# A change to a kernel

A Trainium2 kernel in raw Bass. Each change is traced through the code before it is run; then its result is given, and at the end why.

## The inputs

From the reference program:

~~~python
D_MODEL = 2048
BATCH = 1
SEQ = 128
DEPTH = 1
DEC_BATCH = 1
DEC_SEQ = 256
PAST_LEN = 128
GRID_W = 64
HEAD_DIM = 128
D_MIX = D_MODEL
D_ATTN = D_MIX // 2
D_CONV = D_MIX - D_ATTN
N_HEADS = D_ATTN // HEAD_DIM
N_KV_HEADS = 2
GQA_GROUP = N_HEADS // N_KV_HEADS
D_KV = N_KV_HEADS * HEAD_DIM
CONV_WIDTH = 3
N_EXPERTS = 16
EC_CAPACITY_FACTOR = 2
D_FF_EXPERT = D_MODEL // 2
Q_BLOCK = 128
ROPE_THETA = 10000.0
RMS_EPS = 1e-6
D_IN_PROJ = D_ATTN + 2 * D_KV + 3 * D_CONV
N_MOD = 6
kernel_name = "hybrid_attn_shortconv_ec_moe_dit_step"
_drawn_inputs = setup_inputs
def setup_inputs(seed: int = 0) -> dict:
    key = jax.random.key(seed)
    ks = jax.random.split(key, 24)
    f32 = jnp.float32
    nrm = lambda k, shape, s: jax.random.normal(k, shape, f32) * s
    d_in_s = D_MODEL ** -0.5
    return {
        "x_prompt": nrm(ks[0], (BATCH, SEQ, D_MODEL), 1.0),
        "x_sample": nrm(ks[1], (DEC_BATCH, DEC_SEQ, D_MODEL), 1.0),
        "cache_k": nrm(ks[2], (DEC_BATCH, DEPTH, PAST_LEN, N_KV_HEADS, HEAD_DIM), 1.0),
        "cache_v": nrm(ks[3], (DEC_BATCH, DEPTH, PAST_LEN, N_KV_HEADS, HEAD_DIM), 1.0),
        "c": nrm(ks[4], (DEC_BATCH, D_MODEL), 1.0),
        "c_ctx": nrm(ks[5], (D_MODEL,), 1.0),
        "w_ada": nrm(ks[6], (DEPTH, D_MODEL, N_MOD * D_MODEL), 0.5 * d_in_s),
        "b_ada": nrm(ks[7], (DEPTH, N_MOD * D_MODEL), 0.02),
        "g_norm1": 1.0 + nrm(ks[8], (DEPTH, D_MODEL), 0.02),
        "w_in": nrm(ks[9], (DEPTH, D_MODEL, D_IN_PROJ), d_in_s),
        "g_q": 1.0 + nrm(ks[10], (DEPTH, HEAD_DIM), 0.02),
        "g_k": 1.0 + nrm(ks[11], (DEPTH, HEAD_DIM), 0.02),
        "conv_w": nrm(ks[12], (DEPTH, CONV_WIDTH, D_CONV), CONV_WIDTH ** -0.5),
        "g_attn_out": 1.0 + nrm(ks[13], (DEPTH, D_ATTN), 0.02),
        "g_conv_out": 1.0 + nrm(ks[14], (DEPTH, D_CONV), 0.02),
        "w_out": nrm(ks[15], (DEPTH, D_MIX, D_MODEL), D_MIX ** -0.5),
        "g_norm2": 1.0 + nrm(ks[16], (DEPTH, D_MODEL), 0.02),
        "w_router": nrm(ks[17], (DEPTH, D_MODEL, N_EXPERTS), d_in_s),
        "w_gate": nrm(ks[18], (DEPTH, N_EXPERTS, D_MODEL, D_FF_EXPERT), d_in_s),
        "w_up": nrm(ks[19], (DEPTH, N_EXPERTS, D_MODEL, D_FF_EXPERT), d_in_s),
        "w_down": nrm(ks[20], (DEPTH, N_EXPERTS, D_FF_EXPERT, D_MODEL), D_FF_EXPERT ** -0.5),
    }
def setup_inputs(seed=0):
    import zlib
    import numpy as np
    out = dict(_drawn_inputs(seed))
    spreads = {}
    factors = {'g_norm1': 2.997, 'g_q': 8.0, 'g_attn_out': 8.0, 'g_conv_out': 8.0, 'g_norm2': 8.0}
    for name, (base, spread) in spreads.items():
        noise = np.random.default_rng([zlib.crc32(name.encode()), seed]).standard_normal(out[name].shape)
        drawn = base * np.exp(spread * noise) if base else spread * noise
        out[name] = __import__('jax').numpy.asarray(drawn.astype(out[name].dtype))
    for name, factor in factors.items():
        out[name] = (out[name] * factor).astype(out[name].dtype)
    return out
~~~

## The kernel

This version passes the check below. Parts that the changes do not touch are left out, as marked.

~~~python
from contextlib import ExitStack
import numpy as np
import concourse.bass as bass
from concourse import mybir
F32 = mybir.dt.float32
F32R = mybir.dt.float32r
ALU = mybir.AluOpType
ACT = mybir.ActivationFunctionType
AX_X = mybir.AxisListType.X
P = 128
D = 2048
KC = D // P
T_CTX, T_LAT = 128, 256
T = T_CTX + T_LAT
NT = T // P
HD = 128
NH, NKV = 8, 2
GROUP = NH // NKV
D_ATTN = NH * HD
D_CONV = D - D_ATTN
AC = D_ATTN // P
CCH = D_CONV // P
D_KV = NKV * HD
N_MOD = 6
NE = 16
FF = D // 2
FC = FF // P
CAP_CTX, CAP_LAT = 2 * T_CTX // NE, 2 * T_LAT // NE
CAP = CAP_CTX + CAP_LAT
PAIRS = NE // 2
ES = 64
# ... lines 32 to 35 left out
SCALE = HD ** -0.5
SLOT = 4096
BLK = 512
UC = 256
UNIT = 8 * UC
RAW = 3
# ... lines 42 to 54 stand in the diff
PER_PAIR = 2 * len(MATS)
RING = 8
WIDE = RING // 2
# ... lines 58 to 65 stand in the diff
    with ExitStack() as ctx:
        def sb(name, shape):
            return ctx.enter_context(nc.sbuf_tensor(name, shape, F32))
        def sem(name):
            return ctx.enter_context(nc.semaphore(name))
# ... lines 71 to 73 left out
        ring = sb("ring", [P, RING, SLOT])
        res = sb("res", [P, KC * T])
        hid_at = here()
        hid = sb("hid", [P, KC * T])
# ... lines 78 to 94 left out
        xT = res[:, :].rearrange("p (k t) -> p k t", k=KC)
        hT = hid[:, :].rearrange("p (k t) -> p k t", k=KC)
        mixT = mix[:, :].rearrange("p (k t) -> p k t", k=KC)
        x_rows = mix[:, :].rearrange("p (n d) -> p n d", n=NT)
        h2_rows = x_rows
# ... lines 100 to 130 left out
        ssum = [late[:, 2 * T:3 * T], late[:, 3 * T:4 * T]]
# ... lines 132 to 146 stand in the diff
        ones = early[:, 32 * KC + KC * NE:32 * KC + KC * NE + P]
        rope = early[:, 32 * KC + KC * NE + P:]
# ... lines 149 to 151 left out
        wr_gain3 = [w.rearrange("p (k e) -> p k e", k=KC) for w in wr_gain]
        shift_prod = mod_rows[0][:, 0:KC * NE]
        shift_sum = mod_rows[0][:, KC * NE:KC * NE + NT * NE].rearrange("p (t e) -> p t e", t=NT)
        vecT = sb("vecT", [P, V_ALL])
        biasT = sb("biasT", [P, N_MOD * KC])
# ... lines 157 to 164 stand in the diff
            assert moe_at[0] <= KC * T
            return hid[:, moe_at[0] - n:moe_at[0]]
# ... lines 167 to 174 stand in the diff
        x_in = [sem(f"x_in{n}") for n in range(NT)]
# ... lines 176 to 178 left out
        hi_ready, lo_ready, unit_used = sem("hi_ready"), sem("lo_ready"), sem("unit_used")
        h_hi, h_parts_ready = sem("h_hi"), sem("h_parts_ready")
        normed, mix_hi, mix_pool = sem("normed"), sem("mix_hi"), sem("mix_pool")
        ada_landed = [sem("ada_landed0"), sem("ada_landed1")]
# ... lines 183 to 193 stand in the diff
        conv_acc, conv_out = sem("conv_acc"), sem("conv_out")
# ... lines 195 to 198 left out
        csq_ready, csq_added = sem("csq_ready"), sem("csq_added")
# ... lines 200 to 211 stand in the diff
        last_turned, last_out = sem("last_turned"), sem("last_out")
# ... lines 213 to 223 left out
        U_QKV = 2 * o_b // UC
        U_CONV = 2 * 3 * D_CONV // UC
        U_OUT = 2 * D // UC
        U_ALL = U_QKV + U_CONV + U_OUT
        OUT_UNITS = [(0, 0), (1, 0), (0, 1), (1, 1)] + [(b, half) for b in range(2, U_OUT // 2) for half in range(2)]
# ... lines 229 to 234 left out
            def link(self, ins):
                self.n += 1
                ins.then_inc(self.s, 1)
                self.eng.wait_ge(self.s, self.n)
        block = ctx.enter_context(nc.Block())
        @block.sync
        def _(sp):
# ... lines 242 to 251 left out
            def unit_load(u, src, half, col, more=0):
                if u >= RAW:
                    sp.wait_ge(lo_ready, more + (u - RAW + 1))
                elif u == RAW - 1:
                    sp.wait_ge(w_used, N_ADA1 - 2)
                elif u == 0:
# ... lines 258 to 268 stand in the diff
                what, e = MATS[q // 2]
                part, slot = q % 2, WIDE_AT[q % WIDE]
                if what == "d":
                    src = down_rows[bass.ds(pair * 2 * FF + e * FF + part * BLK, BLK), :].rearrange("(p j) n -> p j n", j=4)
                else:
                    src = (gate_rows if what == "g" else up_rows)[bass.ds(pair * 2 * D + e * D + part * 1024, 1024), :]\
                        .rearrange("(p k) n -> p k n", k=8)
                rows = src.shape[1]
                dst = ring[:, slot:slot + 2, :].rearrange("p s n -> p (s n)").rearrange("p (k n) -> p k n", k=rows)
                lo, hi = (0, rows) if sub is None else (sub * rows // 2, (sub + 1) * rows // 2)
                sp.dma_start(dst[:, lo:hi, :], src[:, lo:hi, :]).then_inc(moe_landed[q % WIDE], 16)
            def last_down_load(q, sub):
                e, part, slot = MATS[q // 2][1], q % 2 * 2 + sub, WIDE_AT[q % WIDE] + sub
                for half in range(2):
                    first = (PAIRS - 1) * 2 * FF + e * FF + half * BLK
                    src = down_rows[first:first + BLK, part * BLK:(part + 1) * BLK].rearrange("(p j) n -> p j n", j=4)
                    dst = ring[:, slot, half * 4 * BLK:(half + 1) * 4 * BLK].rearrange("p (j n) -> p j n", j=4)
                    sp.dma_start(dst, src).then_inc(last_landed[part], 16)
            sp.wait_ge(unit_used, U_QKV + U_CONV)
            for slot in FIRST_LOADS:
                if slot == 7:
# ... lines 290 to 304 stand in the diff
            for j, used in ((0, 1), (1, 2)):
                sp.wait_ge(moe_used, LAST + used)
                expert_load(PAIRS - 1, j + WIDE)
            for j, used in ((2, 3), (3, 4)):
                sp.wait_ge(moe_used, LAST + used)
# ... lines 310 to 325 left out
        def _(pool):
# ... lines 327 to 329 left out
            def ada_load(m, k, j):
                pool.wait_ge(ada_free, k + (KC * (m - 2) + 1))
                pool.dma_start(ada_buf[j], ada_rows[bass.ds(k * P, P), m * D:(m + 1) * D]).then_inc(ada_landed[j], 16)
            for m in range(2, N_MOD):
                with pool.Fori(0, KC // 2 if m < N_MOD - 1 else KC // 2 - 1) as i:
                    for j in range(2):
                        ada_load(m, 2 * i + j, j)
# ... lines 337 to 354 stand in the diff
                return nc.tensor.matmul(out, lhsT, rhs, start=start, stop=stop, skip_group_check=True)
            pe.wait_ge(small_in, 16 * 11)
            nc.tensor.transpose(bank[1][:, 0:V_ALL], vec_rows, ident[0:V_ALL, 0:V_ALL])
            nc.tensor.transpose(bank[2][:, 0:N_MOD * KC], bias_rows, ident[0:N_MOD * KC, 0:N_MOD * KC]).then_inc(vec_turned, 1)
            def turn_groups(groups, src, banks, done, free):
                for g in groups:
                    free(g)
                    for j in range(4):
                        last = nc.tensor.transpose(banks[g % len(banks)][:, j * P:(j + 1) * P], src(g, j), ident[:, :])
                    last.then_inc(done, 1)
# ... lines 365 to 392 left out
            def event(n):
                m, k = 2 + n // (KC + 1), n % (KC + 1)
                if k < KC:
                    t = KC * (m - 2) + k
                    if k == 0 and m > 2:
                        pe.wait_ge(mod_read, m)
                    pe.wait_ge(ada_landed[t % 2], 16 * (t // 2 + 1))
                    ada(bank[0], k, ada_buf[t % 2], k == 0).then_inc(ada_free, 1)
                else:
                    pe.wait_ge(mod_rows_out, m + 1)
                    turn_mod(bank[0], mod_rows[0])
# ... lines 404 to 477 left out
            def half_chunk(u, j, half, values, ready=None, out=None):
                out = out or 1 + j
                for kk in range(8):
                    k = 8 * half + kk
                    if ready:
                        ready(k)
                    for wp, hh in THREE:
                        last = mm(bank[out][:, 0:T], weights_tile(u, kk, j, wp), values(hh, k),
                                  k == 0 and wp + hh == 0, k == KC - 1 and wp == 1)
                return last
# ... lines 488 to 521 left out
            for n in range(4):
# ... lines 523 to 525 left out
                for j in range(2):
# ... lines 527 to 529 left out
                    if j == 1:
                        last.then_inc(unit_used, 1)
                    elif half:
                        last.then_inc(out_acc, 1)
# ... lines 534 to 597 stand in the diff
                    k = 4 * q + kk
# ... lines 599 to 634 left out
            def turn_act(i, e):
                pe.wait_ge(act_ready, 2 * i + (e + 1))
                for j in range(4):
                    last = nc.tensor.transpose(bank[4][:, j * P:(j + 1) * P], act[:, j * P:(j + 1) * P], ident[:, :])
# ... lines 639 to 646 stand in the diff
                    part, slot = q % 2, WIDE_AT[q % WIDE]
# ... lines 648 to 655 stand in the diff
                        pe.wait_ge(act_ready, 2 * i + e)
# ... lines 657 to 663 stand in the diff
                            pe.wait_ge(y_out, 2 * i + e)
                        turn_act(i, e)
                    if last_pair and what == "d":
                        for sub in range(2):
# ... lines 668 to 670 left out
                            down_block(slot + sub, e, block, out).then_inc(moe_used, 1)
                            if e == 1:
                                if block:
# ... lines 674 to 680 stand in the diff
                        for sub in range(2):
                            if first and q < 2:
                                for quarter in ([0, 1], [2], [3], [])[2 * q + sub]:
                                    gather_quarter(quarter)
# ... lines 685 to 692 stand in the diff
                            pe.wait_ge(y_out, 2 * i)
                        else:
                            pe.wait_ge(mod_read, N_MOD)
# ... lines 696 to 727 left out
        def _(act_e):
            a = act_e
            def copy(out, in_):
# ... lines 731 to 737 stand in the diff
            a.dma_start(vec_rows[V_TAP:V_ALL, :], conv_w[0].rearrange("w (k p) -> (w k) p", p=P)).then_inc(small_in, 16)
            a.dma_start(bias_rows, b_ada[0].rearrange("(k p) -> k p", p=P)).then_inc(small_in, 16)
# ... lines 740 to 768 left out
            for k in range(1, KC, 2):
# ... lines 770 to 776 left out
                copy(hp[:, 0, k, :], xhatT[:, k, :]).then_inc(h_hi, 1)
# ... lines 778 to 780 left out
# ... lines 781 to 786 stand in the diff
# ... lines 787 to 869 left out
            def sq2_chunk(c):
# ... lines 871 to 873 left out
                nc.scalar.activation(sq2[c % 2], xT[:, c, :], ACT.Square).then_inc(sq2_ready, 1)
            for s in range(1, U_OUT + 1):
                if 1 < s < U_OUT - 1:
# ... lines 877 to 907 stand in the diff
# ... lines 908 to 916 left out
            def round_of(i, first=False, last_pair=False):
                silu(i, 0, first)
                for e in range(2):
                    a.wait_ge(give_turned, 2 * i + (e + 1))
                    copy(giveT[e], bank[2 + e][:, 0:T]).then_inc(giveT_ready, 1)
# ... lines 922 to 934 stand in the diff
            round_of(PAIRS - 1, last_pair=True)
            for q in range(4):
                a.wait_ge(moe_used, LAST + 13 + q)
# ... lines 938 to 945 left out
        def _(v):
# ... lines 947 to 957 left out
            for k in range(KC):
                v.wait_ge(sq_ready, k + 1)
                if k == 0:
                    copy(ssum1, sq1[0]).then_inc(sq_added, 1)
                else:
# ... lines 963 to 973 stand in the diff
            for k in range(KC):
                last = tt(xhatT[:, k, :], xT[:, k, :], ssum1, ALU.mult)
# ... lines 976 to 1041 left out
            def after_events(lo, hi):
                for n in range(lo, min(hi, EVENTS_FRONT)):
# ... lines 1044 to 1049 stand in the diff
            for u in range(U_QKV):
# ... lines 1051 to 1163 left out
            def sq2_add(c):
                v.wait_ge(sq2_ready, c + 1)
                if c:
                    v.wait_ge(sq2_added, c)
                tt(ssum2, ssum2, sq2[c % 2], ALU.add).then_inc(sq2_added, 1)
# ... lines 1169 to 1174 stand in the diff
                    ch.link(tt(shift_prod.rearrange("p (k e) -> p k e", k=KC), wr,
                               mod3[:, 3 * KC:4 * KC, n:n + 1].to_broadcast([P, KC, NE]), ALU.mult))
                    ch.link(nc.vector.tensor_reduce(shift_sum[:, n, :], shift_prod.rearrange("p (k e) -> p e k", k=KC), AX_X, ALU.add))
                copy(shift_sum[:, 2, :], shift_sum[:, 1, :]).then_inc(router_ready, 1)
            for s in range(1, U_OUT + 1):
# ... lines 1180 to 1187 left out
                for c in DRAINED[s - 1]:
                    if c < KC - 2:
# ... lines 1190 to 1243 stand in the diff
                tt(give[:, :, 0:2 * ES].rearrange("p t (e s) -> p t e s", e=2), by_tile,
# ... lines 1245 to 1254 stand in the diff
                               ALU.mult, ALU.add)
                last.then_inc(added, 1)
            def round_of(i, first=False, last_pair=False):
                for e in range(2):
# ... lines 1259 to 1262 left out
                    if e == 0:
                        if not first:
                            for k in range(KC):
                                v.wait_ge(sent, 16 * i + (k - 15))
                                add(k, 4 + k % 4)
                        if not last_pair:
# ... lines 1269 to 1283 stand in the diff
                round_of(i)
# ... lines 1285 to 1289 left out
def constants():
    out = np.zeros((P, C_ALL), np.float32)
    out[:, C_ID:C_ID + P] = np.eye(P, dtype=np.float32)
    half = HD // 2
# ... lines 1294 to 1297 left out
    for n in range(T_LAT // P):
        rows = ang[n * P:(n + 1) * P]
# ... lines 1300 to 1306 stand in the diff
_OUTS = [(1, T_CTX, D), (1, T_LAT, D), (1, 1, T_CTX, NKV, HD), (1, 1, T_CTX, NKV, HD)]
# ... lines 1308 to 1321 left out
~~~

## The check

Each version is built for the chip and then run in the instruction-level simulator with its race detector on. The run must end, and the outputs must be finite and agree with the reference within bounds. A version can fail by a data race, a semaphore race, a deadlock, NaN or inf, wrong values, a read of memory that it has not written, or a refusal by the build. The simulator fills memory that was never written with NaN and refuses most reads of bytes that still belong to an earlier tile.

## Change 1, to the kernel above

~~~diff
--- before.py
+++ after.py
@@ -42,13 +42,11 @@
 PARTS = 2
 BANK = 512
 COLS = [(0, T_CTX), (T_CTX, T)]
-EXP_AFTER = 5
-H2_POOL = [k for k in range(KC) if k % 3 == 2]
-H2_ACT = [k for k in range(KC) if k % 3 != 2]
 EVENTS = 4 * (KC + 1)
-EVENTS_FRONT = EVENTS - 5
+EVENTS_FRONT = EVENTS - 4
 C_ID, C_ROPE, C_IOTA = 0, P, P + 256
-C_ALL = C_IOTA + ES
+C_OFF = C_IOTA + ES
+C_ALL = C_OFF + 1
 V_C, V_CTX, V_G1, V_G2, V_GA, V_GC, V_TAP = 0, 16, 32, 48, 64, 72, 80
 V_ALL = V_TAP + 3 * CCH
 MATS = [("g", 0), ("u", 0), ("g", 1), ("d", 0), ("u", 1), ("d", 1)]
@@ -58,8 +56,9 @@
 LAST = PER_PAIR * (PAIRS - 1)
 FIRST_BANKS = [1, 2, 5, 6]
 LAST_BANKS = [2, 3, 0, 1]
-WIDE_AT = [4, 6, 2, 0]
-FIRST_LOADS = [4, 5, 6, 0, 2, 3, 7, 1]
+WIDE_AT = [4, 0, 2, 6]
+FIRST_LOADS = [4, 5, 6, 0, 1, 2, 3, 7]
+HALF_FIRST = WIDE
 def build(nc, x_prompt, x_sample, cache_k, cache_v, c, c_ctx, w_ada, b_ada, g_norm1, w_in, g_q, g_k, conv_w,
           g_attn_out, g_conv_out, w_out, g_norm2, w_router, w_gate, w_up, w_down, consts,
           y_prompt, y_sample, state_k, state_v):
@@ -132,15 +131,9 @@
         mod_rows = [late[:, 4 * T:4 * T + BANK], kv_flat[:, 0:BANK]]
         ada_buf = [ring[:, 7, 0:D], ring[:, 7, D:2 * D]]
         sq2, ssum2 = sq, ssum[0]
-        rt = ring[:, 1, :]
-        rstd2 = rt[:, 0:T]
-        affT, work, mask, rank = (rt[0:NE, n * T:(n + 1) * T] for n in (1, 2, 3, 4))
-        lg = rt[:, 5 * T:5 * T + NT * NE].rearrange("p (n e) -> p n e", n=NT)
-        r_small = rt[:, 5 * T + 64:5 * T + 64 + 16]
-        lg_parts = rt[:, 6 * T:7 * T]
-        top8 = rt[0:NE, 5 * T + 96:5 * T + 96 + 8]
         ident = sb("ident", [P, P])
-        iota = sb("iota", [P, ES])
+        iota_off = sb("iota", [P, ES + 1])
+        iota, rank_off = iota_off[:, 0:ES], iota_off[:, ES:ES + 1]
         early = sb("early", [P, 32 * KC + KC * NE + P + 256])
         cond = early[:, 0:32 * KC].rearrange("p (k n) -> p k n", k=KC)
         wr = early[:, 32 * KC:32 * KC + KC * NE].rearrange("p (k e) -> p k e", k=KC)
@@ -157,8 +150,8 @@
         mod3 = sb("mod", [P, N_MOD * KC, 2])
         gain = sb("gain", [P, 2, KC, 2])
         stat = sb("stat", [P, 32])
-        slotP = sb("slotP", [P, 6 * PAIRS])
-        affP = sb("affP", [P, 6 * PAIRS])
+        perm_raw = sb("perm_raw", [P, 4 * KC]).rearrange("p (m n k) -> p m n k", m=2, n=2)
+        perm_vec = sb("perm_vec", [P, 3 * KC]).rearrange("p (m k) -> p m k", m=3)
         moe_at = [0]
         def moe_piece(n):
             moe_at[0] += n
@@ -167,8 +160,20 @@
         xs = moe_piece(KC * PW).rearrange("p (k s) -> p k s", k=KC)
         act = moe_piece(BANK)
         actT = moe_piece(BANK)
+        rt_at = moe_at[0]
         y_sb = [moe_piece(2 * BANK), moe_piece(2 * BANK)]
         giveT = [moe_piece(T), moe_piece(T)]
+        slotP, affP = moe_piece(6 * PAIRS), moe_piece(6 * PAIRS)
+        rt = hid[:, rt_at:rt_at + 4 * BANK]
+        lg_parts = rt[:, 0:T]
+        RT = 64
+        aff2 = rt[:, T:T + 2 * RT].rearrange("p (h e) -> p h e", h=2)
+        work, mask, rank = (rt[0:RT, T + 2 * RT + n * T_LAT:T + 2 * RT + (n + 1) * T_LAT] for n in range(3))
+        small_at = T + 2 * RT + 3 * T_LAT
+        lg = rt[:, small_at:small_at + NT * NE].rearrange("p (n e) -> p n e", n=NT)
+        r_small = rt[:, small_at + 64:small_at + 80]
+        top8 = rt[0:RT, small_at + 96:small_at + 104]
+        rstd2 = stat[:, 20:20 + NT]
         psum = ctx.enter_context(nc.psum_tensor("psum", [P, 8, BANK], F32))
         bank = [psum[:, i, :] for i in range(8)]
         small_in, cache_in, wr_in = sem("small_in"), sem("cache_in"), sem("wr_in")
@@ -183,11 +188,11 @@
         ada_free = sem("ada_free")
         moe_landed = [sem(f"moe_landed{n}") for n in range(WIDE)]
         last_landed = [sem(f"last_landed{n}") for n in range(4)]
-        moe_used = sem("moe_used")
+        moe_used, half_used = sem("moe_used"), sem("half_used")
         vec_turned, vec_ready, cond_ready = sem("vec_turned"), sem("vec_ready"), sem("cond_ready")
         x_turned, x_out_dve, x_out_act = sem("x_turned"), sem("x_out_dve"), sem("x_out_act")
         sq_ready, sq_added, sums_done = sem("sq_ready"), sem("sq_added"), sem("sums_done")
-        var_ready, std_ready = sem("var_ready"), sem("std_ready")
+        var_ready, std_ready, inv_ready = sem("var_ready"), sem("std_ready"), sem("inv_ready")
         gains_ready, mod_rows_out, mod_turned, mod_read = sem("gains_ready"), sem("mod_rows_out"), sem("mod_turned"), sem("mod_read")
         h_dve, h_act = sem("h_dve"), sem("h_act")
         qkv_acc, qkv_out = sem("qkv_acc"), sem("qkv_out")
@@ -200,12 +205,12 @@
         mix_ready = sem("mix_ready")
         out_acc, x1_ready = sem("out_acc"), sem("x1_ready")
         sq2_ready, sq2_added = sem("sq2_ready"), sem("sq2_added")
-        h2n_ready, h2_act, h2n_pool, h2_pool = sem("h2n_ready"), sem("h2_act"), sem("h2n_pool"), sem("h2_pool")
+        vecs_in, perm_moved, perm_ready, padded = sem("vecs_in"), sem("perm_moved"), sem("perm_ready"), sem("padded")
         router_ready = sem("router_ready")
         logits_done, logits_out, logits_turned, shifted, exp2_done, aff_ready = sem("logits_done"), sem("logits_out"), sem("logits_turned"), sem("shifted"), sem("exp2_done"), sem("aff_ready")
         aff_turned, rank_ready, rank_turned, routed = sem("aff_turned"), sem("rank_ready"), sem("rank_turned"), sem("routed")
         rows_turned, rows_out = sem("rows_turned"), sem("rows_out")
-        pick_ready, gathered, xs_dve, xs_act = sem("pick_ready"), sem("gathered"), sem("xs_dve"), sem("xs_act")
+        pick_ready, gathered, xs_ready, xs_scaled = sem("pick_ready"), sem("gathered"), sem("xs_ready"), sem("xs_scaled")
         give_ready, give_turned, giveT_ready = sem("give_ready"), sem("give_turned"), sem("giveT_ready")
         sil_ready, act_ready, act_turned, actT_ready = sem("sil_ready"), sem("act_ready"), sem("act_turned"), sem("actT_ready")
         y_out, y_last, sent, added = sem("y_out"), sem("y_last"), sem("sent"), sem("added")
@@ -258,11 +263,23 @@
                     sp.wait_ge(w_used, N_ADA1 - 3)
                 sp.dma_start(raw_unit(u).rearrange("p (k n) -> p k n", n=UC), src[:, 8 * half:8 * half + 8, bass.ds(col, UC)])\
                     .then_inc(raw_landed[u % RAW], 16)
+            def perm_move(m):
+                sp.wait_ge(mod_rows_out, m + 1)
+                for j in range(4):
+                    for n in range(2):
+                        sp.dma_start(perm_raw[64 * (j % 2):64 * (j % 2) + 64, m - 3, n, 8 * (j // 2):8 * (j // 2) + 8],
+                                     mod_rows[0][32 * j + n:32 * j + n + 1, :]).then_inc(perm_moved, 16)
             for u in range(U_QKV):
                 unit_load(u, in_rows, u % 2, u // 2 * UC)
-            with sp.Fori(0, D_CONV // UC) as i:
+            def conv_loads(i):
                 for j in range(6):
                     unit_load(U_QKV + j, in_rows, j % 2, i * UC + (o_u, o_c, o_b)[j // 2], 6 * i)
+            with sp.Fori(0, 2) as i:
+                conv_loads(i)
+            perm_move(3)
+            with sp.Fori(2, D_CONV // UC) as i:
+                conv_loads(i)
+            perm_move(4)
             for j, (b, half) in enumerate(OUT_UNITS):
                 unit_load(U_QKV + U_CONV + j, out_rows, half, b * UC)
             def expert_load(pair, q, sub=None):
@@ -290,15 +307,22 @@
                     sp.wait_ge(ada_free, 2 + 64)
                 if slot == 0:
                     sp.wait_ge(lo_ready, U_ALL)
+                if slot == 1:
+                    sp.wait_ge(unit_used, U_ALL - 1)
                 if slot == 2:
                     sp.wait_ge(unit_used, U_ALL)
                 if slot == 3:
-                    sp.wait_ge(logits_done, 1)
-                if slot == 1:
-                    sp.wait_ge(routed, 1)
-                    sp.wait_ge(h2_pool, len(H2_POOL))
+                    sp.wait_ge(sums_done, 4)
                 expert_load(0, WIDE_AT.index(slot // 2 * 2), slot % 2)
-            with sp.Fori(0, PAIRS - 1) as i:
+            for j in range(HALF_FIRST):
+                sp.wait_ge(half_used, j + 1)
+                expert_load(0, j + WIDE, 0)
+                sp.wait_ge(moe_used, j + 1)
+                expert_load(0, j + WIDE, 1)
+            for j in range(HALF_FIRST, PER_PAIR):
+                sp.wait_ge(moe_used, j + 1)
+                expert_load((j + WIDE) // PER_PAIR, (j + WIDE) % PER_PAIR)
+            with sp.Fori(1, PAIRS - 1) as i:
                 for j in range(PER_PAIR):
                     sp.wait_ge(moe_used, PER_PAIR * i + (j + 1))
                     expert_load(i + (j + WIDE) // PER_PAIR, (j + WIDE) % PER_PAIR)
@@ -337,18 +361,10 @@
             for k in range(LO_EARLY):
                 pool.wait_ge(mix_hi, k + 1)
                 nc.gpsimd.tensor_tensor(ap[:, 1, k, :], mixT[:, k, :], ap[:, 0, k, :].bitcast(F32), ALU.subtract).then_inc(mix_pool, 1)
-            pool.wait_ge(gains_ready, 2)
-            pool.wait_ge(h2n_ready, 1)
-            for n, k in enumerate(H2_POOL):
-                nc.gpsimd.tensor_tensor(hT[:, k, :], xT[:, k, :], rstd2, ALU.mult).then_inc(h2n_pool, 1)
-                pool.wait_ge(h2n_pool, n + 1)
-                for c_n, (lo, hi) in enumerate(COLS):
-                    last = nc.gpsimd.tensor_scalar(hT[:, k, lo:hi], hT[:, k, lo:hi], gain[:, 1, k, c_n:c_n + 1],
-                                                   mod3[:, 3 * KC + k, c_n:c_n + 1], ALU.mult, ALU.add)
-                last.then_inc(h2_pool, 1)
-                if n == 0:
-                    for j in range(2):
-                        ada_load(N_MOD - 1, KC - 2 + j, j)
+            for j in range(2):
+                ada_load(N_MOD - 1, KC - 2 + j, j)
+            pool.wait_ge(unit_used, U_ALL - 1)
+            nc.gpsimd.memset(aff2, -1.0).then_inc(padded, 1)
         @block.tensor
         def _(pe):
             def mm(out, lhsT, rhs, start, stop):
@@ -534,64 +550,64 @@
                     if n == 0 and j == 0:
                         pe.wait_ge(csq_added, CCH)
                         mm(bank[4][:, 0:T], ones, ssum[1], True, True).then_inc(sums_done, 1)
-            def out_block(b, more):
-                for half in range(2):
-                    u = U_QKV + U_CONV + 2 * b + half
-                    pe.wait_ge(lo_ready, 2 * more + (u + 1))
-                    for j in range(2):
-                        if half == 0:
-                            pe.wait_ge(x1_ready, 2 * more + (2 * b + j - 1))
-                        last = half_chunk(u, j, half, mixed)
-                        if j == 1:
-                            last.then_inc(unit_used, 1)
-                        elif half:
-                            last.then_inc(out_acc, 1)
-            with pe.Fori(0, 3) as i:
-                out_block(2, 2 * i)
-                out_block(3, 2 * i)
+            def out_half(b, half):
+                u = U_QKV + U_CONV + 2 * b + half
+                pe.wait_ge(lo_ready, u + 1)
+                for j in range(2):
+                    if half == 0:
+                        pe.wait_ge(x1_ready, 2 * b + j - 1)
+                    last = half_chunk(u, j, half, mixed)
+                    if j == 1:
+                        last.then_inc(unit_used, 1)
+                    elif half:
+                        last.then_inc(out_acc, 1)
+            def router(chunks):
+                for k in chunks:
+                    j = 32 * (k % 4)
+                    pe.wait_ge(x1_ready, k + 1)
+                    for n, (lo, hi) in enumerate(COLS):
+                        last = mm(bank[5 + n][j:j + NE, lo:hi], wr_gain3[n][:, k, :], xT[:, k, lo:hi], k < 4, k >= KC - 4)
+                return last
+            for b in range(2, U_OUT // 2):
+                out_half(b, 0)
+                if b == 6:
+                    pe.wait_ge(router_ready, 1)
+                    mm(bank[4][:, 0:NT * NE], ones, shift_sum.rearrange("p t e -> p (t e)"), True, True)
+                    router(range(0, 10))
+                if b == 7:
+                    router(range(10, 13))
+                out_half(b, 1)
+            event(EVENTS_FRONT)
+            router(range(13, KC)).then_inc(logits_done, 1)
             pe.wait_ge(sq2_added, KC - 2)
-            mm(bank[3][:, 0:T], ones, ssum2, True, False)
-            pe.wait_ge(sq2_ready, KC - 1)
-            mm(bank[3][:, 0:T], ones, sq2[0], False, False)
             pe.wait_ge(sq2_ready, KC)
-            mm(bank[3][:, 0:T], ones, sq2[1], False, True).then_inc(sums_done, 1)
-            pe.wait_ge(router_ready, 1)
-            mm(bank[2][:, 0:NT * NE], ones, shift_sum.rearrange("p t e -> p (t e)"), True, True)
-            for k in range(KC):
-                j = 32 * (k % 4)
-                for n, (lo, hi) in enumerate(COLS):
-                    out = bank[4 if n else 2][j:j + NE, lo + P:hi + P]
-                    last = mm(out, wr_gain3[n][:, k, :], xT[:, k, lo:hi], k < 4, k >= KC - 4)
-            last.then_inc(logits_done, 1)
-            event(EVENTS_FRONT)
-            event(EVENTS_FRONT + 1)
+            for t in range(NT):
+                for n, squares in enumerate((ssum2, sq2[0], sq2[1])):
+                    last = mm(bank[4][:, 64 + t:65 + t], squares[:, t * P:(t + 1) * P], ones[:, 0:1], n == 0, n == 2)
+            last.then_inc(sums_done, 1)
+            rows_banks = [bank[7], bank[1], bank[2], bank[5]]
             def rows_free(g):
-                k = g // NT * 4 + 3
-                if g % NT == 0:
-                    pe.wait_ge(h2_act, sum(n <= k for n in H2_ACT))
-                    pe.wait_ge(h2_pool, sum(n <= k for n in H2_POOL))
                 if g >= 4:
                     pe.wait_ge(rows_out, g - 3)
             def rows_src(g, j):
-                return hT[:, g // NT * 4 + j, g % NT * P:(g % NT + 1) * P]
-            rows_banks = [bank[5], bank[6], bank[7], bank[1]]
-            pe.wait_ge(logits_out, 1)
+                return xT[:, g // NT * 4 + j, g % NT * P:(g % NT + 1) * P]
+            turn_groups(range(3), rows_src, rows_banks, rows_turned, rows_free)
+            pe.wait_ge(logits_out, 2)
             for t in range(NT):
                 last = nc.tensor.transpose(bank[3][:, t * P:(t + 1) * P], lg_parts[:, t * P:(t + 1) * P], ident[:, :])
             last.then_inc(logits_turned, 1)
-            turn_groups(range(3), rows_src, rows_banks, rows_turned, rows_free)
+            turn_groups(range(3, 5), rows_src, rows_banks, rows_turned, rows_free)
+            event(EVENTS_FRONT + 1)
             pe.wait_ge(aff_ready, 1)
-            for t in range(NT):
-                last = nc.tensor.transpose(bank[3][0:NE, t * P:(t + 1) * P], lg[:, t, :], ident[:, :])
+            for h in range(2):
+                last = nc.tensor.transpose(bank[3][0:RT, h * P:(h + 1) * P], aff2[:, h, :], ident[:, :])
             last.then_inc(aff_turned, 1)
-            turn_groups(range(3, 6), rows_src, rows_banks, rows_turned, rows_free)
+            turn_groups(range(5, 9), rows_src, rows_banks, rows_turned, rows_free)
             event(EVENTS_FRONT + 2)
-            turn_groups(range(6, 9), rows_src, rows_banks, rows_turned, rows_free)
-            event(EVENTS_FRONT + 3)
             turn_groups(range(9, 12), rows_src, rows_banks, rows_turned, rows_free)
             pe.wait_ge(rank_ready, 1)
-            for t in range(NT):
-                last = nc.tensor.transpose(bank[4][:, t * NE:(t + 1) * NE], rank[:, t * P:(t + 1) * P], ident[0:NE, 0:NE])
+            for h in range(2):
+                last = nc.tensor.transpose(bank[4][:, P + h * RT:P + (h + 1) * RT], rank[:, h * P:(h + 1) * P], ident[0:RT, 0:RT])
             last.then_inc(rank_turned, 1)
             def gather_quarter(q):
                 for kk in range(4):
@@ -639,8 +655,8 @@
                 last.then_inc(act_turned, 1)
                 pe.wait_ge(giveT_ready, 2 * i + 2)
                 pe.wait_ge(actT_ready, 2 * i + (e + 1))
-            def landed(i, q):
-                pe.wait_ge(moe_landed[q % WIDE], 48 * i + 16 * (q // WIDE + 2))
+            def landed(i, q, first):
+                pe.wait_ge(moe_landed[q % WIDE], 48 * i + (32 if first and q < WIDE else 16 * (q // WIDE + 3)))
             def round_of(i, first=False, last_pair=False):
                 for q in range(PER_PAIR):
                     what, e = MATS[q // 2]
@@ -648,8 +664,7 @@
                     start = first and e == 0
                     if part == 0 and what == "g":
                         if e == 0 and not first:
-                            pe.wait_ge(xs_dve, 2 * i + 2)
-                            pe.wait_ge(xs_act, 2 * i + 2)
+                            pe.wait_ge(xs_ready, 4 * i + 4)
                         if not start:
                             pe.wait_ge(sil_ready, 2 * i + e)
                     if part == 0 and what == "u" and not start:
@@ -657,7 +672,7 @@
                     if part == 0 and what == "d":
                         if e == 1 and not last_pair:
                             gather(i + 1)
-                            pe.wait_ge(xs_act, 2 * i + 3)
+                            pe.wait_ge(xs_ready, 4 * i + 5)
                         if not first:
                             pe.wait_ge(added, 16 * i)
                         if not start:
@@ -674,7 +689,7 @@
                                     turn_result(block - 1)
                                 send_last(block)
                         continue
-                    landed(i, q)
+                    landed(i, q, first)
                     if what == "d":
                         last = down(slot, e, part)
                     else:
@@ -685,8 +700,10 @@
                                 if q == 0 and sub == 0:
                                     pe.wait_ge(mod_rows_out, N_MOD)
                                     turn_mod(bank[2], act)
-                                pe.wait_ge(xs_dve if sub else xs_act, q + 1)
+                                pe.wait_ge(xs_ready, 2 * q + sub + 1)
                             last = up_or_gate(slot, what, e, part, sub)
+                            if first and q < HALF_FIRST and sub == 0:
+                                last.then_inc(half_used, 1)
                     last.then_inc(moe_used, 1)
                     if q == 3:
                         if not first:
@@ -731,7 +748,7 @@
                 return nc.scalar.activation(out, in_, ACT.Copy)
             a.dma_start(ident[:, :], consts[:, C_ID:C_ID + P]).then_inc(small_in, 16)
             a.dma_start(rope, consts[:, C_ROPE:C_ROPE + 256]).then_inc(small_in, 16)
-            a.dma_start(iota[:, :], consts[:, C_IOTA:C_IOTA + ES]).then_inc(small_in, 16)
+            a.dma_start(iota_off[:, :], consts[:, C_IOTA:C_IOTA + ES + 1]).then_inc(small_in, 16)
             for src, row, n in ((c, V_C, 16), (c_ctx.rearrange("(a d) -> a d", a=1), V_CTX, 16), (g_norm1, V_G1, 16),
                                 (g_norm2, V_G2, 16), (g_attn_out, V_GA, AC), (g_conv_out, V_GC, CCH)):
                 a.dma_start(vec_rows[row:row + n, :], src[0].rearrange("(k p) -> k p", p=P)).then_inc(small_in, 16)
@@ -781,6 +798,10 @@
             a.dma_start(vc, cache_v[0, 0].rearrange("s h d -> s (h d)")).then_inc(cache_in, 16)
             a.dma_start(gqk[:, 0:HD], g_q[0].partition_broadcast(P)).then_inc(cache_in, 16)
             a.dma_start(gqk[:, HD:2 * HD], g_k[0].partition_broadcast(P)).then_inc(cache_in, 16)
+            a.dma_start(perm_vec[:, 0:2, :].rearrange("p m (a b) -> p m a b", a=2),
+                        b_ada[0, 3 * D:5 * D].rearrange("(m a p b) -> p m a b", m=2, a=2, p=P)).then_inc(vecs_in, 16)
+            a.dma_start(perm_vec[:, 2, :].rearrange("p (a b) -> p a b", a=2),
+                        g_norm2[0].rearrange("(a p b) -> p a b", a=2, p=P)).then_inc(vecs_in, 16)
             a.dma_start(wr, w_router[0].rearrange("(k p) e -> p k e", p=P)).then_inc(wr_in, 16)
             for u in range(U_QKV):
                 if u:
@@ -877,31 +898,22 @@
                     hi_part(U_QKV + U_CONV + s + 1)
                 for chunk in DRAINED[s]:
                     sq2_chunk(chunk)
+            a.wait_ge(logits_done, 1)
+            copy(lg_parts[:, 0:T_CTX], bank[5][:, 0:T_CTX]).then_inc(logits_out, 1)
             root(rstd2)
-            a.wait_ge(gains_ready, 2)
-            rows_banks = [bank[5], bank[6], bank[7], bank[1]]
+            rows_banks = [bank[7], bank[1], bank[2], bank[5]]
             def rows_copy_out(groups):
                 for g in groups:
                     a.wait_ge(rows_turned, g + 1)
                     part, half = g // NT // 2, g // NT % 2
-                    copy(h2_rows[:, g % NT, part * 1024:(part + 1) * 1024].rearrange("p (a b) -> p a b", a=8)[:, :, 64 * half:64 * half + 64],
-                         rows_banks[g % 4][:, :].rearrange("p (b a) -> p a b", a=8)).then_inc(rows_out, 1)
-            for m, k in enumerate(H2_ACT):
-                a.wait_ge(h2n_ready, m + 1)
-                for n, (lo, hi) in enumerate(COLS):
-                    last = nc.scalar.activation(hT[:, k, lo:hi], hT[:, k, lo:hi], ACT.Identity,
-                                                scale=gain[:, 1, k, n:n + 1], bias=mod3[:, 3 * KC + k, n:n + 1])
-                last.then_inc(h2_act, 1)
-                if m == EXP_AFTER:
-                    a.wait_ge(shifted, 1)
-                    nc.scalar.activation(lg, lg, ACT.Exp).then_inc(exp2_done, 1)
-                if m == 7:
-                    rows_copy_out(range(3))
-            rows_copy_out(range(3, 12))
-            def xs_copy(i):
-                for q in (0, 2):
-                    a.wait_ge(gathered, 4 * i + (q + 1))
-                    copy(xs[:, 4 * q:4 * q + 4, :], bank[4 + q][:, :].rearrange("p (k s) -> p k s", k=4)).then_inc(xs_act, 1)
+                    nc.scalar.activation(h2_rows[:, g % NT, part * 1024:(part + 1) * 1024].rearrange("p (a b) -> p a b", a=8)[:, :, 64 * half:64 * half + 64],
+                                         rows_banks[g % 4][:, :].rearrange("p (b a) -> p a b", a=8), ACT.Copy,
+                                         scale=rstd2[:, g % NT:g % NT + 1]).then_inc(rows_out, 1)
+            a.wait_ge(inv_ready, 1)
+            rows_copy_out(range(1))
+            a.wait_ge(shifted, 1)
+            nc.scalar.activation(lg, lg, ACT.Exp).then_inc(exp2_done, 1)
+            rows_copy_out(range(1, 12))
             def silu(i, e, first):
                 a.wait_ge(moe_used, PER_PAIR * i + (2 + 4 * e))
                 if not (first and e == 0):
@@ -922,13 +934,11 @@
                 silu(i, 1, first)
                 rows_copy(i, 0, last_pair)
                 if not last_pair:
-                    xs_copy(i + 1)
                     rows_copy(i, 1)
             def result_out(q):
                 for t in range(NT):
                     a.wait_ge(last_turned, NT * q + t + 1)
                     copy(y_rows[:, t, q * BLK:(q + 1) * BLK], bank[4 + t][:, :]).then_inc(last_out, 1)
-            xs_copy(0)
             round_of(0, first=True)
             with a.Fori(1, PAIRS - 1) as i:
                 round_of(i)
@@ -963,11 +973,15 @@
                     v.wait_ge(sq_added, k)
                     tt(ssum1, ssum1, sq1[k % 2], ALU.add).then_inc(sq_added, 1)
             roots = [0]
-            def invert_root(out, sums, n):
+            def invert_root(out, sums, n, done=None):
                 roots[0] += 1
                 ts(out, sums, 1.0 / n, EPS, ALU.mult, ALU.add).then_inc(var_ready, 1)
                 v.wait_ge(std_ready, roots[0])
-                ch.link(nc.vector.reciprocal(out, out))
+                if done is None:
+                    ch.link(nc.vector.reciprocal(out, out))
+                else:
+                    nc.vector.reciprocal(out, out).then_inc(done, 1)
+                    v.wait_ge(done, 1)
             v.wait_ge(sums_done, 1)
             invert_root(ssum1, bank[3][:, 0:T], D)
             v.wait_ge(x_out_act, 6)
@@ -1044,6 +1058,8 @@
                     m, k = 2 + n // (KC + 1), n % (KC + 1)
                     if k == KC - 1:
                         v.wait_ge(ada_free, 2 + KC * (m - 1))
+                        if m == 4:
+                            v.wait_ge(perm_moved, 16 * 8)
                         copy(mod_rows[0], bank[0][:, :]).then_inc(mod_rows_out, 1)
                     if k == KC:
                         mod_out(m)
@@ -1169,6 +1185,13 @@
             def router():
                 gains(1, 4, V_G2)
                 v.wait_ge(wr_in, 16)
+                v.wait_ge(perm_moved, 16 * 16)
+                v.wait_ge(vecs_in, 32)
+                for m in range(2):
+                    last = tt(perm_raw[:, m, :, :], perm_raw[:, m, :, :], perm_vec[:, m, :].unsqueeze(1).to_broadcast([P, 2, KC]), ALU.add)
+                ch.link(last)
+                stt(perm_raw[:, 1, :, :], perm_raw[:, 1, :, :], 1.0, perm_vec[:, 2, :].unsqueeze(1).to_broadcast([P, 2, KC]),
+                    ALU.add, ALU.mult).then_inc(perm_ready, 1)
                 for n in range(2):
                     tt(wr_gain3[n], wr, gain[:, 1, :, n:n + 1].to_broadcast([P, KC, NE]), ALU.mult)
                 for n in range(2):
@@ -1190,54 +1213,47 @@
                         sq2_add(c)
                 if s == 6:
                     router()
+            v.wait_ge(logits_done, 1)
+            copy(lg_parts[:, T_CTX:T], bank[6][:, T_CTX:T]).then_inc(logits_out, 1)
             v.wait_ge(sums_done, 4)
-            v.wait_ge(unit_used, U_ALL)
-            invert_root(rstd2, bank[3][:, 0:T], D)
-            v.wait_ge(x1_ready, KC)
-            def h2_norm(chunks):
-                for k in chunks:
-                    tt(hT[:, k, :], xT[:, k, :], rstd2, ALU.mult).then_inc(h2n_ready, 1)
-            h2_norm(H2_ACT[:6])
-            v.wait_ge(logits_done, 1)
-            for n, (lo, hi) in enumerate(COLS):
-                last = tt(lg_parts[:, lo:hi], bank[4 if n else 2][:, lo + P:hi + P], rstd2[:, lo:hi], ALU.mult)
-            last.then_inc(logits_out, 1)
-            h2_norm(H2_ACT[6:8])
+            invert_root(rstd2, bank[4][:, 64:64 + NT], D, inv_ready)
             v.wait_ge(logits_turned, 1)
             parts = bank[3][:, 0:T].rearrange("p (t j e) -> p t e j", t=NT, j=4)
+            by_token = [P, NT, NE]
             ch.link(nc.vector.tensor_reduce(lg, parts[:, :, 0:NE, :], AX_X, ALU.add))
-            ch.link(tt(lg, lg, bank[2][:, 0:NT * NE].rearrange("p (t e) -> p t e", t=NT), ALU.add))
+            ch.link(tt(lg, lg, rstd2.unsqueeze(2).to_broadcast(by_token), ALU.mult))
+            ch.link(tt(lg, lg, bank[4][:, 0:NT * NE].rearrange("p (t e) -> p t e", t=NT), ALU.add))
             ch.link(nc.vector.tensor_reduce(r_small[:, 0:3], lg, AX_X, ALU.max))
-            tt(lg, lg, r_small[:, 0:3].unsqueeze(2).to_broadcast([P, NT, NE]), ALU.subtract).then_inc(shifted, 1)
-            h2_norm(H2_ACT[8:])
+            tt(lg, lg, r_small[:, 0:3].unsqueeze(2).to_broadcast(by_token), ALU.subtract).then_inc(shifted, 1)
             v.wait_ge(exp2_done, 1)
             ch.link(nc.vector.tensor_reduce(r_small[:, 3:6], lg, AX_X, ALU.add))
             ch.link(nc.vector.reciprocal(r_small[:, 6:9], r_small[:, 3:6]))
-            tt(lg, lg, r_small[:, 6:9].unsqueeze(2).to_broadcast([P, NT, NE]), ALU.mult).then_inc(aff_ready, 1)
+            v.wait_ge(padded, 1)
+            tt(aff2[:, 0:2, 0:NE], lg[:, 1:NT, :], r_small[:, 7:9].unsqueeze(2).to_broadcast([P, 2, NE]), ALU.mult)
+            tt(aff2[:, 0, 2 * NE:3 * NE], lg[:, 0, :], r_small[:, 6:7].to_broadcast([P, NE]), ALU.mult).then_inc(aff_ready, 1)
             v.wait_ge(aff_ready, 1)
             def by_pair(ap):
                 return ap[:, 0:6 * PAIRS].rearrange("p (i t e) -> p t i e", t=NT, e=2)
-            ch.link(copy(by_pair(affP), lg.rearrange("p t (i e) -> p t i e", e=2)))
+            def from_tiles(out, tiles):
+                copy(by_pair(out)[:, 1:NT], tiles[:, :, 0:NE].rearrange("p t (i e) -> p t i e", e=2))
+                return copy(by_pair(out)[:, 0], tiles[:, 0, 2 * NE:3 * NE].rearrange("p (i e) -> p i e", e=2))
+            ch.link(from_tiles(affP, aff2))
             v.wait_ge(aff_turned, 1)
-            copy(affT, bank[3][0:NE, 0:T])
-            ch.link(copy(work, bank[3][0:NE, 0:T]))
-            for cap, (lo, hi) in ((CAP_CTX, COLS[0]), (CAP_LAT, COLS[1])):
+            ch.link(copy(work, bank[3][0:RT, 0:T_LAT]))
+            for cap, rows in ((CAP_CTX, RT), (CAP_LAT - CAP_CTX, NE)):
                 for _ in range(cap // 8):
-                    ch.link(nc.vector.max(top8, work[:, lo:hi]))
-                    ch.link(nc.vector.match_replace(work[:, lo:hi], top8, work[:, lo:hi], -1.0))
+                    ch.link(nc.vector.max(top8[0:rows], work[0:rows]))
+                    ch.link(nc.vector.match_replace(work[0:rows], top8[0:rows], work[0:rows], -1.0))
             ch.link(ts(mask, work, 0.0, None, ALU.is_lt))
-            for first, (lo, hi) in ((0.0, COLS[0]), (float(CAP_CTX), COLS[1])):
-                last = nc.vector.tensor_tensor_scan(rank[:, lo:hi], mask[:, lo:hi], affT[:, lo:hi], first, ALU.add, ALU.bypass)
-            ch.link(last)
-            ch.link(tt(rank, rank, mask, ALU.mult))
-            ts(rank, rank, -1.0, None, ALU.add).then_inc(rank_ready, 1)
+            ch.link(nc.vector.tensor_tensor_scan(rank, mask, mask, 0.0, ALU.add, ALU.bypass))
+            stt(rank, rank, rank_off[0:RT], mask, ALU.add, ALU.mult).then_inc(rank_ready, 1)
             v.wait_ge(rank_turned, 1)
-            copy(by_pair(slotP), bank[4][:, 0:NT * NE].rearrange("p (t i e) -> p t i e", t=NT, e=2)).then_inc(routed, 1)
+            from_tiles(slotP, bank[4][:, P:P + 2 * RT].rearrange("p (h e) -> p h e", h=2)).then_inc(routed, 1)
             def make(i):
                 six = [P, 6, ES]
                 pick3 = pick.rearrange("p (a s) -> p a s", a=6)
                 tt(pick3, slotP[:, bass.ds(6 * i, 6)].unsqueeze(2).to_broadcast(six),
-                   iota[:, :].unsqueeze(1).to_broadcast(six), ALU.is_equal).then_inc(pick_ready, 1)
+                   iota.unsqueeze(1).to_broadcast(six), ALU.is_equal).then_inc(pick_ready, 1)
                 v.wait_ge(pick_ready, i + 1)
                 aff = affP[:, bass.ds(6 * i, 6)].rearrange("p (t e) -> p t e", e=2)
                 by_tile = pick.rearrange("p (t e s) -> p t e s", t=NT, e=2)
@@ -1245,10 +1261,20 @@
                    aff.unsqueeze(3).to_broadcast([P, NT, 2, ES]), ALU.mult)
                 last = tt(give[:, :, 2 * ES:], by_tile[:, :, 0, :], aff[:, :, 0:1].to_broadcast([P, NT, ES]), ALU.mult)
                 last.then_inc(give_ready, 1)
-            def xs_copy(i):
-                for q in (1, 3):
+            def xs_out(i, quarters):
+                v.wait_ge(perm_ready, 1)
+                for q in quarters:
                     v.wait_ge(gathered, 4 * i + (q + 1))
-                    copy(xs[:, 4 * q:4 * q + 4, :], bank[4 + q][:, :].rearrange("p (k s) -> p k s", k=4)).then_inc(xs_dve, 1)
+                    src = bank[4 + q][:, :].rearrange("p (k e s) -> p k e s", k=4, e=2)
+                    dst = xs[:, 4 * q:4 * q + 4, :].rearrange("p k (e s) -> p k e s", e=2)
+                    for n, (lo, hi) in enumerate(((0, CAP_CTX), (CAP_CTX, ES))):
+                        scale = perm_raw[:, 1, n, 4 * q:4 * q + 4].unsqueeze(2).unsqueeze(3).to_broadcast([P, 4, 2, hi - lo])
+                        tt(dst[:, :, :, lo:hi], src[:, :, :, lo:hi], scale, ALU.mult).then_inc(xs_scaled, 1)
+                    for n, (lo, hi) in enumerate(((0, CAP_CTX), (CAP_CTX, ES))):
+                        shift = perm_raw[:, 0, n, 4 * q:4 * q + 4].unsqueeze(2).unsqueeze(3).to_broadcast([P, 4, 2, hi - lo])
+                        v.wait_ge(xs_scaled, 8 * i + (2 * q + n + 1))
+                        last = tt(dst[:, :, :, lo:hi], dst[:, :, :, lo:hi], shift, ALU.add)
+                    last.then_inc(xs_ready, 1)
             def add(k, b):
                 for n, (lo, hi) in enumerate(COLS):
                     last = stt(xT[:, k, lo:hi], bank[b][:, lo:hi], mod3[:, 5 * KC + k, n:n + 1], xT[:, k, lo:hi],
@@ -1269,15 +1295,17 @@
                             v.wait_ge(give_turned, 2 * i + 2)
                             make(i + 1)
                     elif not last_pair:
-                        xs_copy(i + 1)
+                        xs_out(i + 1, range(3))
                     v.wait_ge(act_turned, 2 * i + (e + 1))
                     copy(actT, bank[4][:, :]).then_inc(actT_ready, 1)
+                    if e and not last_pair:
+                        xs_out(i + 1, range(3, 4))
             v.wait_ge(routed, 1)
             v.wait_ge(rows_out, 12)
             v.wait_ge(ada_free, 2 + 64)
             make(0)
             copy(act, bank[0][:, :]).then_inc(mod_rows_out, 1)
-            xs_copy(0)
+            xs_out(0, range(4))
             mod_out(N_MOD - 1)
             round_of(0, first=True)
             with v.Fori(1, PAIRS - 1) as i:
@@ -1300,7 +1328,8 @@
         o = C_ROPE + n * P
         out[:, o:o + 64] = np.cos(rows)
         out[:, o + 64:o + 128] = np.sin(rows)
-    out[:, C_IOTA:] = np.arange(ES, dtype=np.float32)
+    out[:, C_IOTA:C_OFF] = 1 + np.arange(ES, dtype=np.float32)
+    out[0:NE, C_OFF] = CAP_CTX
     return out
 _INS = ["x_prompt", "x_sample", "cache_k", "cache_v", "c", "c_ctx", "w_ada", "b_ada", "g_norm1", "w_in", "g_q", "g_k",
         "conv_w", "g_attn_out", "g_conv_out", "w_out", "g_norm2", "w_router", "w_gate", "w_up", "w_down"]
~~~

### Trace

1. The diff, in order.
   - Constants: `EVENTS_FRONT` becomes 64, `C_OFF` is added, and `WIDE_AT`/`FIRST_LOADS` are reordered.
   - Router scratch moves from ring slot 1 into `hid` (`rt`, aliasing `y_sb`). `slotP`/`affP` move into `hid`; `rstd2` moves to `stat[:, 20:23]`.
   - `perm_raw`, `perm_vec` and their DMAs are new.
   - SP: `perm_move`, new slot waits, and `half_used` split loads.
   - Pool: the h2 work goes and a memset of `aff2` arrives.
   - PE: the output loop is unrolled, router matmuls use banks 5/6, sums use bank 4, and rows are turned from `xT`.
   - ACT: row copies are scaled by `rstd2`. DVE: ranking over 64 rows, and `xs_out` applies scale and shift.

2. Events. `EVENTS_FRONT` = 68-4 = 64, so event 64 has m=5, k=13, t=61. The tail runs events 64, 65 and 66 (k=13, 14, 15). The k=16 turn remains in the first gather as `turn_mod(bank[2], act)`, after `mod_rows_out` reaches `N_MOD`. The DVE copy into `act` waits `ada_free` 66 = 2+64. The counts agree.

3. `hid` space. `xs` 2048, `act` 512 and `actT` 512 give `rt_at` = 3072. `y_sb` adds 2048, `giveT` 768, and `slotP` plus `affP` 96: 5984 in all, below 6144. Inside `rt`: `lg_parts` 384, `aff2` to 512, three work rows to 1280, and `top8` ends at 1384, below 2048. SBUF growth elsewhere is 17 words before padding.

4. Does the memset of `aff2` (`hid` columns 3456..3583) overwrite operands of the last output unit? The lines placing `ap` are left out, so the overlap cannot be settled. `pool.wait_ge(unit_used, U_ALL - 1)` alone leaves unit 51 running. But the preceding `ada_load(N_MOD - 1, 15, 1)` first waits `ada_free` >= 15+49 = 64 = 2+62, which is event t=61, namely `event(EVENTS_FRONT)`. PE issues that after every `out_half`, and the Trainium skill's TensorE page states that matmuls start and complete in program order. All unit 51 reads are therefore finished before the memset, wherever `ap` lies.

5. Other early `hid` writes: both `lg_parts` copies wait `logits_done`, set after the final `router(range(13, KC))`, also behind all output matmuls. The removed `unit_used` wait guarded the old ring scratch and is covered for the new address.

6. `perm_move`. Row `32*j+n`, column c is feature 512j+c. It lands at partition 64(j%2)+c//8, k = 8(j//2)+c%8, so the feature equals 1024a+8p+b. `perm_vec` uses `(a p b)`, the same map, and so do the expert rows `(p k)`. Each move adds 8x16 = 128. At m=4 DVE waits 128 before overwriting `mod_rows[0]`, and the second set cannot start before that copy because it waits `mod_rows_out` 5. `router` waits 256 before `shift_prod` reuses those bytes. `vecs_in` 32 counts two DMAs. Could SP block the loads that lead to event 32? The event schedule is left out; no printed line closes a cycle.

7. PE banks. After `out_half(6, 0)`, which waited `x1_ready` 12, `router(range(0, 10))` needs only 10. `range(10, 13)` comes after a wait of 14; the last group waits up to 16. Banks 5/6 held `FIRST_BANKS` outputs, drained at `x1_ready` 4. Each k%4 uses its own quadrant, so its start flag clears only that quadrant's bits. In bank 4, shift uses columns 0..47 and sums 64..66; each later start clears bits but leaves shift data, as the PSUM page states.

8. Sums: `ssum2` covers chunks 0..13 and `sq2` the last two, with waits `sq2_added` 14 and `sq2_ready` 16. The output [128,1] per tile is the token sum. ACT takes the root, DVE inverts into `inv_ready`, and ACT waits that before scaling rows.

9. Row turns: groups 0..2 use banks 7, 1, 2. `x1_ready` 16 has drained 1 and 2. Group 3 uses bank 5 after `logits_out` 2. Group 4 waits `rows_out` 1, which ACT issues before waiting `shifted`; `logits_turned` precedes group 4, so no cycle forms.

10. Ranking. `aff2` columns 0..15 hold latent experts and 32..47 context; the rest are -1, and DVE waits `padded`. Two rounds of eight on 64 rows and two more on 16 rows give 16 context and 32 latent picks. Does padding, which makes `mask` 1, corrupt ranks? Context padding occupies columns 128..255, after its 128 tokens in the scan; padding rows are not copied by `from_tiles`. Ranks become 1..16 and 17..48, unpicked 0, while iota is 1..64. Slots 48..63 receive only a shift, and `give` is zero there.

11. Bank 4 columns 128..255 receive rank transposes after DVE's earlier reads. `routed` and `rows_out` 12 precede `make(0)`, so gathers into 4..7 find drained banks.

12. `xs_out`: the scale's operands are one PSUM and one SBUF tensor, legal on VectorE. `xs_scaled` gates each shift with 8i+2q+n+1, and `xs_ready` counts 4 per pair. PE waits 1..4 first and 4i+4 before later pairs. After gathering i+1 it waits 4i+5 before reusing bank 4. DVE supplies quarters 0..2 before waiting for `act_turned`, and quarter 3 afterwards, before the next gate. Overwriting `xs` follows `gathered`, itself after the last `u` matmul.

13. Loads. q0..q3 occupy slots 4, 0, 2, 6, two halves of 16 each: wait 32. The split reloads for q4..q7 reach 64 = 16(1+3); q8 gives 80; pair 1, q0 gives 96 = 48+48. `half_used` rises four times, in order, after sub 0 reads its first slot. Slot 3 waits `sums_done` 4 and slot 7 keeps `ada_free` 66.

14. No fault follows from the printed lines. The riskiest new access is the Pool memset of `aff2`, closed by the `ada_free` 64 wait in `ada_load` and PE's in-order completion. The left-out event schedule and `ap`, `stat` and `y_rows` placements carry the residual risk. The forecast is a pass.

Verdict before the run: it passes the check (chance of passing: 77 in 100).

### Result

The version passed the check. It also gave the right result on a Trainium2 chip.

## Why change 1 passed

A near version failed with a semaphore race:

~~~text
SemaphoreRace: PE (I-4453) waits for semaphore $183 logits_out >= 1, which can be met by DVE (I-7319) (incremented it to 1) and also by Activation (I-6240) (incremented it to 2): on hardware the wait may pass after either.
~~~

From that version to this one:

~~~diff
--- before.py
+++ after.py
@@ -593,5 +593,5 @@
                 return xT[:, g // NT * 4 + j, g % NT * P:(g % NT + 1) * P]
             turn_groups(range(3), rows_src, rows_banks, rows_turned, rows_free)
-            pe.wait_ge(logits_out, 1)
+            pe.wait_ge(logits_out, 2)
             for t in range(NT):
                 last = nc.tensor.transpose(bank[3][:, t * P:(t + 1) * P], lg_parts[:, t * P:(t + 1) * P], ident[:, :])
~~~

The easiest place to break was the handoff of the router logits. One side had been a single producer: the old DVE lines made both halves and ended in one `last.then_inc(logits_out, 1)`, so a wait for 1 was exact. The change splits the work. Activation runs `copy(lg_parts[:, 0:T_CTX], bank[5][:, 0:T_CTX]).then_inc(logits_out, 1)`, and DVE runs `copy(lg_parts[:, T_CTX:T], bank[6][:, T_CTX:T]).then_inc(logits_out, 1)`. Both wait only for `logits_done`, and nothing orders them against each other.

The line that holds is `pe.wait_ge(logits_out, 2)`: only two increments exist, so 2 means both copies finished, in either order. PE then transposes all three tiles of `lg_parts`, and row group 3 may take bank 5.

The near version differs only in waiting for 1. Its message names that PE wait, met by DVE (I-7319) to 1 and also by Activation (I-6240) to 2. The deciding rule is in the message: one wait must not be satisfiable by either of two unordered increments. The code shows what could follow: PE reading the uncopied half, or overwriting bank 5 under Activation's read. Wrong values from that are likely, not run.

The trace in hindsight. The forecast was right. Step 9 decided the risky place with "Group 3 uses bank 5 after `logits_out` 2"; it covers bank 5 but does not count the two producers or name the `lg_parts` transposes that the same wait protects. Step 5 gave both copies' start, not their completion. The recounted values stand: event 64 has t=61, `hid` ends at 5984 of 6144, `ada_free` 64 is 2+62, and pair 1, q0 needs 96.

Left-out lines carried the event schedule in step 6, the `ap` placement in step 4 (answered there by order), the drain of banks in steps 7 and 9, and the placements named in step 14. The pass, also on the chip, settles the cycle doubt of step 6 and the residual doubts of step 14 for this build.

To carry over. When a change splits one producer into copies on two engines that increment the same semaphore, check that the consumer's wait equals the sum of both increments, and list every buffer and bank which that wait guards.
